# A change to a kernel

A Trainium2 kernel in Tile. Each change is traced through the code before it is run; then its result is given, and at the end why.

## The inputs

From the reference program:

~~~python
D_MODEL = 1024
BATCH = 1
SEQ = 2048
DEPTH = 1
N_META = 16
D_SSD = D_MODEL
SSD_HEAD_DIM = 64
SSD_HEADS = D_SSD // SSD_HEAD_DIM
SSD_GROUPS = 4
SSD_STATE = 128
SSD_CONV_K = 4
SSD_CHUNK = 128
SSD_CONV_DIM = D_SSD + 2 * SSD_GROUPS * SSD_STATE
GLA_HEADS = 4
GLA_DK = D_MODEL // 2
GLA_DV = D_MODEL
GLA_HEAD_K = GLA_DK // GLA_HEADS
GLA_HEAD_V = GLA_DV // GLA_HEADS
GLA_GATE_RANK = 16
GLA_GATE_TEMP = 16.0
GLA_CHUNK = 64
N_BRANCH = 2
D_BRANCH = D_MODEL
IN_WIDTHS = (
    D_SSD,
    SSD_CONV_DIM,
    SSD_HEADS,
    GLA_DK,
    GLA_DK,
    GLA_DV,
    GLA_DV,
    GLA_GATE_RANK,
    N_BRANCH * D_MODEL,
)
N_IN = sum(IN_WIDTHS)
EPS = 1e-6
kernel_name = "hybrid_ssd_gla_gated_merge"
_drawn_inputs = setup_inputs
def setup_inputs(seed: int = 0) -> dict:
    key = jax.random.key(seed)
    ks = jax.random.split(key, 16)
    f32 = jnp.float32
    nrm = jax.random.normal
    x = nrm(ks[0], (BATCH, SEQ, D_MODEL), f32)
    meta_tokens = nrm(ks[1], (N_META, D_MODEL), f32)
    norm_w = 1.0 + 0.02 * nrm(ks[2], (DEPTH, D_MODEL), f32)
    w_in = nrm(ks[3], (DEPTH, D_MODEL, N_IN), f32) * D_MODEL ** -0.5
    conv_w = nrm(ks[4], (DEPTH, SSD_CONV_K, SSD_CONV_DIM), f32) * SSD_CONV_K ** -0.5
    conv_b = 0.02 * nrm(ks[5], (DEPTH, SSD_CONV_DIM), f32)
    dt_init = jnp.exp(jax.random.uniform(ks[6], (DEPTH, SSD_HEADS), f32,
                                         minval=math.log(1e-3), maxval=math.log(1e-1)))
    dt_bias = dt_init + jnp.log(-jnp.expm1(-dt_init))
    a_log = jnp.log(jax.random.uniform(ks[7], (DEPTH, SSD_HEADS), f32, minval=1.0, maxval=16.0))
    d_skip = 1.0 + 0.1 * nrm(ks[8], (DEPTH, SSD_HEADS), f32)
    ssd_norm_w = 1.0 + 0.02 * nrm(ks[9], (DEPTH, D_SSD), f32)
    gla_gate_w2 = nrm(ks[10], (DEPTH, GLA_GATE_RANK, GLA_DK), f32) * GLA_GATE_RANK ** -0.5
    gla_gate_b = 0.5 * nrm(ks[11], (DEPTH, GLA_DK), f32)
    gla_norm_w = 1.0 + 0.02 * nrm(ks[12], (DEPTH, GLA_HEAD_V), f32)
    w_branch = nrm(ks[13], (DEPTH, N_BRANCH, D_BRANCH, D_MODEL), f32) * D_BRANCH ** -0.5
    w_out = nrm(ks[14], (DEPTH, D_MODEL, D_MODEL), f32) * D_MODEL ** -0.5
    final_norm_w = 1.0 + 0.02 * nrm(ks[15], (D_MODEL,), f32)
    return {"x": x, "meta_tokens": meta_tokens, "norm_w": norm_w, "w_in": w_in,
            "conv_w": conv_w, "conv_b": conv_b, "dt_bias": dt_bias, "a_log": a_log,
            "d_skip": d_skip, "ssd_norm_w": ssd_norm_w, "gla_gate_w2": gla_gate_w2,
            "gla_gate_b": gla_gate_b, "gla_norm_w": gla_norm_w, "w_branch": w_branch,
            "w_out": w_out, "final_norm_w": final_norm_w}
def setup_inputs(seed=0):
    import zlib
    import numpy as np
    out = dict(_drawn_inputs(seed))
    spreads = {}
    factors = {'norm_w': 3.013,
     'conv_b': 19.448,
     'ssd_norm_w': 200.0,
     'gla_norm_w': 106.192,
     'final_norm_w': 23.433,
     'd_skip': 62.073}
    for name, (base, spread) in spreads.items():
        noise = np.random.default_rng([zlib.crc32(name.encode()), seed]).standard_normal(out[name].shape)
        drawn = base * np.exp(spread * noise) if base else spread * noise
        out[name] = __import__('jax').numpy.asarray(drawn.astype(out[name].dtype))
    for name, factor in factors.items():
        out[name] = (out[name] * factor).astype(out[name].dtype)
    return out
~~~

## The kernel

This version passes the check below. Parts that the changes do not touch are left out, as marked.

~~~python
from contextlib import ExitStack, nullcontext
from itertools import chain
import concourse.bass as bass
import concourse.tile as tile
from concourse import mybir
from concourse._compat import with_exitstack
F32 = mybir.dt.float32
F32R = mybir.dt.float32r
BF16 = mybir.dt.bfloat16
U8 = mybir.dt.uint8
AF = mybir.ActivationFunctionType
ALU = mybir.AluOpType
P = 128
D = 1024
KT = 8
META = 16
BLK = 512
NCH = BLK // P
SG = 4
GH = 4
# ... lines 21 to 29 left out
LATE_G = 2
# ... lines 31 to 35 left out
T_GLA = 16
T_GATE = 32
@with_exitstack
def trunk_kernel(ctx: ExitStack, tc: tile.TileContext, xm, xmt, w_feat, w_tok, w_v3, w_zm, w_br, w_o,
# ... lines 40 to 42 left out
    nblk = seq // BLK
    cnt = [0]
    def mk(pool, shape, dt, tag, **kw):
        cnt[0] += 1
        return pool.tile(shape, dt, tag=tag, name=f"{tag}_{cnt[0]}", **kw)
    base = ctx.enter_context(tc.tile_pool(name="base", bufs=1))
    wdram = ctx.enter_context(tc.tile_pool(name="wdram", bufs=1, space=bass.MemoryType.DRAM))
# ... lines 50 to 52 left out
    def left(name):
        return wdram.tile([P, BLK], F32, tag=name, name=name, bufs=1)
    u_left = [[left(f"u_{b}_{kt}") for kt in range(KT)] for b in range(nblk)]
    y_left = [[[left(f"y{n}_{b}_{kt}") for kt in range(KT)] for b in range(nblk)] for n in range(2)]
    HB = BLK // 2
    UNIT = 2 * BLK
    nsb = seq // UNIT
    def make_sums(pool, tag, nb, braw, sums, j, c, store):
        cs = slice(c * HB, (c + 1) * HB)
        pair = [mk(pool, [P, 512], F32, tag, bufs=nb).rearrange("p (i c) -> p i c", i=2) for _ in range(2)]
        for r, (k, t) in zip((t[:, i] for t in pair for i in range(2)), ((0, 1), (0, 0), (1, 1), (1, 0))):
# ... lines 64 to 69 left out
        for dst, src in zip(sums, pair):
            store.dma_start(dst[j][:, :, cs], src)
    def new_sums(name):
        return [[wdram.tile([P, 2, BLK], F32, tag=f"{name}_t{i}_{j}", name=f"{name}_t{i}_{j}", bufs=1)
                 for j in range(4)] for i in range(2)]
    def braw_u(s):
        return lambda k, t: u_left[2 * s + t][k]
    def braw_y(n, s):
        return lambda k, t: y_left[n][2 * s + t][k]
    def braw_o(k, t):
        return w_o[t, :, k * BLK:(k + 1) * BLK]
# ... lines 81 to 96 stand in the diff
    uodd = inputs.enter_context(tc.tile_pool(name="uodd", bufs=KT))
    wpool = inputs.enter_context(tc.tile_pool(name="wpool", bufs=3))
    first = ctx.enter_context(ExitStack())
    def pool1(name, bufs):
        return first.enter_context(tc.tile_pool(name=name, bufs=bufs, side="right"))
    bpool, wk, sm, const = pool1("bpool", 1), pool1("wk", 2), pool1("sm", 4), pool1("const", 1)
    mk(bpool, [P, 8], F32, "pad")
    mk(spool, [P, 16], F32, "pad", bufs=1)
    pj = ctx.enter_context(tc.tile_pool(name="pj", bufs=3, space=bass.MemoryType.PSUM))
    pt = ctx.enter_context(tc.tile_pool(name="pt", bufs=3, space=bass.MemoryType.PSUM))
    pc = ctx.enter_context(tc.tile_pool(name="pc", bufs=2, space=bass.MemoryType.PSUM))
    def act_tile(dt=F32):
        return mk(wk, [P, 64 + BLK], dt, "act", bufs=NACT)
# ... lines 110 to 125 left out
    ones_t = mk(wk, [P, P], F32, "bt")
    nc.vector.memset(ones_t, 1.0)
    nc.scalar.activation(ones_r, ones_t, AF.Copy)
    s_ssd = const.tile([P, SG, 256], F32, name="s_ssd")
    s_gla = const.tile([P, GH, 256], F32, name="s_gla")
    tails = const.tile([P, 16, 3], F32, name="tails")
    nc.vector.memset(tails, 0.0)
    PAIRS = ("z12", "z3v0", "v12")
# ... lines 134 to 138 left out
    def load_w(key, src, off=0):
        if key in ready:
            return ready.pop(key)
        n = src.shape[-1]
        hl = whl_tile(off)[:, :, :n]
        if key in kept:
            nc.sync.dma_start(hl.bitcast(F32), kept[key])
        else:
            save(2)
            raw = raws.pop(key) if key in raws else load_raw(src)
            split_at[:] = [nc.scalar.activation(hl[:, 0], raw, AF.Copy)]
            with tc.issue_after(first_rows[0].ins) if key == "zm_0" else nullcontext():
                nc.gpsimd.tensor_tensor(hl[:, 1], raw, hl[:, 0].bitcast(F32), op=ALU.subtract)
            kept[key] = wdram.tile([P, 2, n], F32, tag="k_" + key, name="k_" + key, bufs=1)
            unsaved.append([(kept[key], hl.bitcast(F32))])
        return hl[:, 0], hl[:, 1]
    def load_half(i, j, q):
        cs = slice(j * 256, (j + 1) * 256)
        hl = whl_tile()
        save(2)
# ... lines 159 to 163 left out
        unsaved.append([])
        for k in range(2):
            key = f"{PAIRS[i]}_{2 * q + k}"
            if key not in kept:
                kept[key] = wdram.tile([P, 2, 512], F32, tag="k_" + key, name="k_" + key, bufs=1)
            unsaved[-1].append((kept[key][:, :, cs], hl[:, :, k * 256:(k + 1) * 256].bitcast(F32)))
# ... lines 170 to 175 left out
    def save(n):
        while len(unsaved) > n:
            for pair in unsaved.pop(0):
                nc.sync.dma_start(*pair)
    def accum(ps, stat, mov, first, last, **kw):
        (sh, sl), (mh, ml) = stat, mov
        nc.tensor.matmul(ps, sh, mh, start=first, stop=False, **kw)
        nc.tensor.matmul(ps, sh, ml, start=False, stop=False, **kw)
        nc.tensor.matmul(ps, sl, mh, start=False, stop=last, **kw)
    def proj_feat(key, src, segs, moving, part=(0, 1), pss=None, off=0):
# ... lines 186 to 194 left out
    def proj_tok(key, src, u, starts, banks, width=256, per=2, sub=None, pieces=2, off=0):
# ... lines 196 to 305 left out
    for _ in fetch_u(0):
# ... lines 307 to 318 left out
    hgw = const.tile([P, 2], F32, name="hgw")
    nc.vector.tensor_scalar(hgw, gla_w, 0.5, None, op0=ALU.mult)
# ... lines 321 to 354 left out
        o.zs, o.feats, o.vt, o.qk, o.gs = {}, {}, {}, {}, {h: [] for h in range(GH)}
# ... lines 356 to 371 left out
        nc.scalar.activation(e, e, AF.Exp, scale=-1.0)
# ... lines 373 to 382 left out
        ps = bank(pt, "pt")
        nc.tensor.matmul(ps[:, :nck * NH], tri, x.rearrange("p c h -> p (c h)"), start=True, stop=True)
        nc.vector.tensor_copy(tkc[:, :nck].rearrange("p c h -> p (c h)"), ps[:, :nck * NH])
        ps = bank(pt, "pt")
# ... lines 387 to 398 left out
        ps = bank(pt, "pt")
# ... lines 400 to 404 left out
    def gates(o):
        m0, tt, chunks, g_all = o.m0, o.tt, o.chunks, o.g_all
        ast = (act_tile(F32R) if m0 else mk(wk, [P, BLK], F32R, "sq", bufs=NSQ))[:48, :tt]
        for a, n in ([(0, META), (m0, BLK)] if m0 else [(0, BLK)]):
            ps = bank(pt, "pt")
            for i, (ca, cn) in enumerate(chunks):
                if a <= ca < a + n:
                    nc.tensor.transpose(ps[:48, ca - a:ca - a + cn], o.alr[:cn, i], ident[:cn, :cn])
            nc.scalar.activation(ast[:, a:a + n], ps[:48, :n], AF.Copy)
            nc.vector.tensor_tensor(ast[:32, a:a + n], ps[:32, :n], ast[:32, a:a + n].bitcast(F32),
                                    op=ALU.subtract)
            nc.scalar.activation(ast[:16, a:a + n], ps[:16, :n], AF.Copy)
        yield
        if not m0:
            yield
        for h2 in range(0, GH, 2):
            gmt = mk(wk, [P, 2, 32 + BLK], F32, "tok4", bufs=NT4)
            for h in (h2, h2 + 1):
                gm = gmt[:, h % 2, :tt]
                gb = gate_b[:, h:h + 1]
                for i, (a, n) in enumerate(o.segs_all):
                    ps = bank(*((pj, "pj") if m0 and i == 0 else (pt, "pt")))
                    nc.tensor.matmul(ps[:, :n], w2[:, h * P:(h + 1) * P], ast[:, a:a + n],
                                     start=True, stop=True)
                    nc.vector.tensor_scalar(gm[:, a:a + n], ps[:, :n], gb, 0.0, op0=ALU.add, op1=ALU.min)
                    evicted[:] = [nc.scalar.activation(g_all[:, h, a:a + n], ps[:, :n], AF.Abs, bias=gb)]
                if m0 and h == 2:
                    yield
            ga = g_all[:, h2:h2 + 2, :tt]
            nc.scalar.activation(ga, ga, AF.Exp, scale=-1.0)
            nc.scalar.activation(ga, ga, AF.Ln, bias=1.0)
            yield
            for h in (h2, h2 + 1):
                def sums(h=h):
                    nc.vector.tensor_tensor(gmt[:, h % 2, :tt], gmt[:, h % 2, :tt], g_all[:, h, :tt], op=ALU.subtract)
                    for a, n in chunks:
                        nc.vector.tensor_tensor_scan(g_all[:, h, a:a + n], ones[:, :n], gmt[:, h % 2, a:a + n], 0.0,
                                                     op0=ALU.mult, op1=ALU.add)
                if m0:
                    put_off.append(sums)
                else:
                    sums()
                yield
            if m0 and not h2:
                yield
# ... lines 450 to 453 left out
        nc.vector.scalar_tensor_tensor(dst, dst, 1.0, ps, op0=ALU.add, op1=ALU.mult)
# ... lines 455 to 475 left out
        for c, ps in enumerate(pss):
# ... lines 477 to 481 left out
    def proj_z3v0(o):
        pss = four_banks(o)
        yield from proj_tok("z3v0", w_tok[1], o.u, o.starts + [0] * o.ci0, list(enumerate(pss)), 512, 1, 256, 4)
        o.zs[3] = z_tile()
        v_tiles(o, 0)
        for c, ps in enumerate(pss[:NCH]):
            gate_z(o.zs[3][:, c], ps[:, :256])
            split(*[t[:, c] for t in o.vt[0]], ps[:, 256:])
        if o.m0:
            nc.vector.tensor_copy(s_gla[:META, 0], pss[NCH][:META, 256:])
        yield
    def proj_v12(o):
        pss = four_banks(o)
        yield from proj_tok("v12", w_tok[2], o.u, o.starts + [0] * o.ci0, list(enumerate(pss)), 512, 1, pieces=4)
        for h in (1, 2):
            v_tiles(o, h)
        if o.b == nblk - 1:
            begin(gla_scan(o, LATE_G))
        for c, ps in enumerate(pss[:NCH]):
            for i in range(2):
                split(*[t[:, c] for t in o.vt[1 + i]], ps[:, i * 256:(i + 1) * 256])
        if o.m0:
            for i in range(2):
                nc.vector.tensor_copy(s_gla[:META, 1 + i], pss[NCH][:META, i * 256:(i + 1) * 256])
        yield
# ... lines 507 to 510 left out
        for r, ps in enumerate(pss):
# ... lines 512 to 541 left out
    def ssd_scan(o, g):
# ... lines 543 to 573 left out
        held, intra, pair = {}, {}, []
# ... lines 575 to 602 left out
        def off(c):
# ... lines 604 to 615 left out
            nc.vector.tensor_tensor(yt[:, c], yo.rearrange("p a c -> p (a c)"), yt[:, c], op=ALU.add)
        def inside():
            for c0 in range(0, NCH, 2):
# ... lines 619 to 625 left out
                nc.vector.tensor_tensor(yt[:, c0:c0 + 2], yt[:, c0:c0 + 2], py, op=ALU.add)
        def gate(cs):
            nc.vector.tensor_tensor(yt[:, cs], yt[:, cs], o.zs[g][:, cs], op=ALU.mult)
        def square(c):
            with behind() if m0 else nullcontext():
                jk = mk(wk, [P, 256], BF16, "junk", bufs=1)
# ... lines 632 to 642 left out
        gate(slice(0, NCH - 1))
# ... lines 644 to 647 left out
        gate(slice(NCH - 1, NCH))
# ... lines 649 to 651 left out
        for c in range(NCH):
            nc.scalar.activation(yt[:, c], yt[:, c], AF.Identity, scale=r[:, c:c + 1])
# ... lines 654 to 656 left out
        for j in range(2):
# ... lines 658 to 660 left out
            yo = mk(wk, [P, BLK], F32, "gg", bufs=4)
            nc.scalar.activation(yo, ps, AF.Identity, scale=hsw[:, 2 * g + j:2 * g + j + 1])
            nc.scalar.dma_start(y_left[0][o.b][2 * g + j], yo)
    def proj_qk(o, h):
        t0 = T_GLA + 4 * h
        qs = act_tile()
        ps, = proj_feat(f"g{t0}", w_feat[t0], o.segs_real, o.mov, off=o.woff)
        evicted[:] = [nc.scalar.activation(qs[:, :BLK], ps, AF.Copy, scale=QSCALE)]
        yield
        kf = act_tile()
        for ps, (a, n) in zip(proj_feat(f"g{t0 + 1}", w_feat[t0 + 1], o.segs_all, o.mov, off=o.woff), o.segs_all):
            evicted[:] = [nc.scalar.activation(kf[:, a:a + n], ps[:, :n], AF.Copy)]
        o.qk[h] = qs, kf
        yield
    def proj_v(o, h):
        v_tiles(o, h)
        pss, places = halves_of(pj, "pj")
        if o.m0:
            pv5 = bank(pt, "pt")
            places.insert(0, (2, pv5[:, :256]))
        key, src = ("v3", w_v3) if h == GH - 1 else (((h + 3) // 2, (h + 3) % 2), None)
        yield from proj_tok(key, src, o.u, [0] * o.ci0 + o.starts, places, off=0 if o.m0 else 48)
        if o.b == nblk - 1:
            begin(gla_scan(o, h, True))
        if o.m0:
            nc.scalar.activation(s_gla[:META, h], pv5[:META, :256], AF.Copy)
        for r, ps in enumerate(pss):
            split(*[t[:, 2 * r:2 * r + 2].rearrange("p c f -> p (c f)") for t in o.vt[h]], ps)
        yield
    def gla_gates(o, h):
        t0 = T_GLA + 4 * h
        gs = o.gs[h]
        for j in range(2):
            args = f"g{t0 + 2 + j}", w_feat[t0 + 2 + j], o.segs_real, o.mov
            if o.b == nblk - 1 and h == GH - 1 and j:
                pss = proj_feat(*args, part=(0,))
                yield
                ps, = proj_feat(*args, part=(1,), pss=pss)
            else:
                ps, = proj_feat(*args, off=o.woff)
            gg = mk(wk, [P, BLK], F32, "gg", bufs=4)
            nc.scalar.activation(gg, ps, AF.Tanh, scale=0.5)
            nc.vector.scalar_tensor_tensor(gg, gg, 1.0, ps, op0=ALU.add, op1=ALU.mult)
            gs.append(gg)
            yield
    def beside_64(tag):
        t = mk(wk, [P, 64 + BLK], F32R, tag, bufs=2)
# ... lines 708 to 714 stand in the diff
        k = kf[:, m0:tt]
        grc = gr.rearrange("p (c t) -> p c t", t=P)
        kd = act_tile()
        gl = mk(sm, [P, NCH + 1], F32, "gl")
        with behind() if m0 else nullcontext():
            nc.scalar.activation(gl[:, :NCH], grc[:, :, P - 1], AF.Copy, scale=ITEMP)
            if m0:
                nc.scalar.activation(gl[:, NCH:], gf[:, META - 1:META], AF.Copy, scale=ITEMP)
        if m0:
            nc.scalar.activation(kd[:, :META], gf[:, :META], AF.Exp, scale=-ITEMP, bias=gl[:, NCH:])
        for c in range(NCH):
            cs = slice(m0 + c * P, m0 + (c + 1) * P)
            nc.scalar.activation(kd[:, cs], gf[:, cs], AF.Exp, scale=-ITEMP, bias=gl[:, c:c + 1])
        nc.vector.tensor_tensor(kd[:, :tt], kd[:, :tt], kf[:, :tt], op=ALU.mult)
# ... lines 729 to 731 left out
        nc.scalar.activation(qg, gr, AF.Exp, scale=ITEMP)
        nc.vector.tensor_tensor(qg, qg, q, op=ALU.mult)
        xa = mk(wk, [P, 2, 64], F32, "xa", bufs=1)
        kqs = {}
        def level_in(half):
# ... lines 737 to 742 left out
            ex = mk(wk, [P, BLK], F32, "sq", bufs=NSQ)
            kq = mk(wk, [P, BLK], F32, "kq", bufs=NKQ)
# ... lines 745 to 748 left out
            nc.scalar.activation(ev[:, :, 0], ev[:, :, 0], AF.Exp, scale=-ITEMP)
            nc.scalar.activation(ev[:, :, 1], ev[:, :, 1], AF.Exp, scale=ITEMP)
# ... lines 751 to 756 left out
        held = {}
        def levels_out(*some):
            pl = {}
            for half in some:
# ... lines 761 to 763 left out
                kq = kqs.pop(half)
# ... lines 765 to 771 left out
            for half, p in pl.items():
                if half == 64:
                    xo = held["far"] = mk(wk, [P, 2, 64], F32, "c1", bufs=NC1)
                    nc.scalar.activation(xo, p, AF.Copy)
                elif half == 32:
                    nc.scalar.activation(xa, p, AF.Copy)
                else:
                    mi = msk[:, LEVELS.index(half), :64].unsqueeze(1).to_broadcast([P, 2, 64])
# ... lines 780 to 783 left out
        if m0:
            ps = bank(pt, "pt")
            nc.tensor.transpose(ps[:META, :P], kd[:, :META], ident)
            btm = mk(wk, [P, P], F32, "bt")
            nc.scalar.activation(btm[:META], ps[:META, :P], AF.Copy)
        kdt = []
        def turn_keys():
# ... lines 791 to 793 left out
            kdt.extend(beside_64("kdt") for _ in range(2))
            split(*[t.rearrange("p c t -> p (c t)") for t in kdt], ps)
        if not last:
# ... lines 797 to 805 left out
        nc.scalar.activation(pn, pn, AF.Exp, scale=ITEMP)
# ... lines 807 to 810 left out
        pd = mk(wk, [P, BLK], F32, "sq", bufs=NSQ)
        nc.vector.tensor_tensor(pd, q, k, op=ALU.mult)
        parts = []
        for src, n, tg, nb in ((pn.rearrange("p r b o -> p (r b o)"), 256, "c1", NC1), (pd, BLK, "sq", NSQ)):
            hl = [mk(wk, [P, n], F32R, tg, bufs=nb) for _ in range(2)]
            split(*hl, src)
            parts.append((hl, n))
# ... lines 818 to 827 left out
        if last:
            turn_keys()
        att = mk(wk, [P, NCH, P], F32, "sq", bufs=NSQ)
# ... lines 831 to 835 left out
        for hl, n in parts:
# ... lines 837 to 839 left out
            sums_.append(ps)
        near = sums_[0][:, :256].rearrange("p (r t) -> p r t", t=P)
        for rows, on in quads:
            nc.vector.copy_predicated(xa[rows], msk[rows, len(LEVELS), :64].unsqueeze(1).to_broadcast([64, 2, 64]),
                                      near[rows, :, on])
        for rows, on in quads:
# ... lines 846 to 850 left out
        atp = [beside_64("atp") for _ in range(2)]
        split(*[t[:, 0::2] for t in atp], att[:, 0::2])
        yield
        ps = bank(pt, "pt")
# ... lines 855 to 857 left out
        def advance(c0):
# ... lines 859 to 861 left out
            for i in range(2):
                c = c0 + i
                states.append(mk(wk, [P, 256], F32, "c1", bufs=NC1) if c < NCH - 1 else s_gla[:, h])
                nc.vector.scalar_tensor_tensor(states[c + 1], states[c], egl[:, c:c + 1], inc[:, i],
                                               op0=ALU.mult, op1=ALU.add)
# ... lines 867 to 869 left out
        ot = mk(wk, [P, NCH, 256], F32, "ot", bufs=1)
        ssq = mk(sm, [P, 4], F32, "ssq")
        for c0 in range(0, NCH, 2):
            two = range(c0, c0 + 2)
            po = bank(pc, "pc").rearrange("p (c f) -> p c f", c=2)
            for i, c in enumerate(two):
# ... lines 876 to 880 left out
            for i, c in enumerate(two):
                jk = mk(wk, [P, 256], BF16, "junk", bufs=1)
                nc.scalar.activation(jk, ot[:, c], AF.Square, accum_out=ssq[:, c:c + 1])
            yield
        with tc.issue_after(summed[-1].ins) if o.b == nblk - 1 and h == GH - 1 and summed else nullcontext():
            r = rstd_of(ssq, 4, 1.0 / 256)
        for c in range(NCH):
            scaled[:] = [nc.scalar.activation(ot[:, c], ot[:, c], AF.Identity, scale=r[:, c:c + 1])]
        yield
        if o.b == nblk - 1 and h == GH - 1:
            yield
        for j in range(2):
# ... lines 893 to 902 stand in the diff
    def step():
        running.extend(begun)
        begun.clear()
        for gen in list(running) if len(running) < 2 or not lastly else list(running)[::-1]:
            if next(gen, running) is running:
                running.remove(gen)
        while put_off:
            with tc.issue_after(convd[-1].ins):
                put_off.pop()()
    def beside_unit(key):
        for j in range(4):
# ... lines 914 to 939 stand in the diff
        loaded = []
        for n in range(KT + 1):
            if n < KT:
                raw = mk(wpool, [P, 512], F32, "wr", bufs=NWR)
                nc.sync.dma_start(raw, u_left[0][n])
                loaded.append(raw)
            if n:
                t = u_tile(0)[:, :, :BLK]
                split(t[:, 0], t[:, 1], loaded[n - 1])
                early_b[1 + (n - 1) // 4, (n - 1) % 4] = t
            yield
    ordered = ExitStack()
    ordered.enter_context(tc.manual_schedule(engines={mybir.EngineType.PE, mybir.EngineType.SP}))
    for b in range(nblk):
        o = new_block(b, next_u[b])
# ... lines 955 to 969 stand in the diff
                late_constants()
        save(0)
    inputs.close()
    def pool2(name, bufs, **kw):
        return ctx.enter_context(tc.tile_pool(name=name, bufs=bufs, reuse_waits="tile", **kw))
    bpl = {6: pool2("bops6", 4)}
    rpl = pool2("raws", 1)
    apl = pool2("aops", 6)
    bt_raws = {"early": (rpl, "br0", 2)}
    g_left = [[left(f"g_{b}_{i}") for i in range(16)] for b in range(nblk)]
    p_left = [[left(f"p_{b}_{d}") for d in range(KT)] for b in range(nblk)]
    m_left = [[wdram.tile([P, 4, BLK], F32, tag=f"m_{b}_{j}", name=f"m_{b}_{j}", bufs=1) for j in range(2)]
              for b in range(nblk)]
    class Stage:
        def __init__(self, name, key, npairs, araw, fetch, use):
            self.name, self.npairs, self.araw, self.fetch, self.use = name, npairs, araw, fetch, use
            self.braw, self.sums = sums[key]
            self.b, self.braws, self.a, self.araws, self.ps, self.snap = {}, {}, {}, {}, {}, {}
        def load_b(self, p, j):
# ... lines 989 to 991 left out
            if p in (7, 5, 3, 4) and self is stages[0]:
# ... lines 993 to 995 left out
            pool, tag, nb = bt_raws["early" if "all" not in bt_raws or (4 * PS.index(p) + j) % 3 == 2 else "all"]
# ... lines 997 to 1016 left out
        def sum_a(self, n):
            a11, a21, a22, a12 = self.araws.pop(n)
            s1, s2, s4 = [mk(rpl, [P, 4, P], F32, "as", bufs=NAS) for _ in range(3)]
            nc.gpsimd.tensor_tensor(s1, a21, a22, op=ALU.add)
# ... lines 1021 to 1023 left out
            self.a[n].update({3: s4, 4: a22, 5: s1, 6: s2, 7: a21})
        def sum_first(self, n):
            a11, a21, a22, a12 = self.araws[n]
            s1, s2 = [mk(rpl, [P, 4, P], F32, "as", bufs=NAS) for _ in range(2)]
            nc.gpsimd.tensor_tensor(s1, a21, a22, op=ALU.add)
            summed[:] = [nc.gpsimd.tensor_tensor(s2, s1, a11, op=ALU.subtract)]
            self.a[n].update({4: a22, 5: s1, 6: s2})
# ... lines 1031 to 1034 left out
        def sum_third(self, n, s2):
            a12 = self.araws.pop(n)[3]
# ... lines 1037 to 1039 left out
        def prep_a(self, n, p):
            src = self.a[n][p]
            t = mk(apl, [P, 2, 4, P], F32R, "a")
            with tc.issue_after(scaled[-1].ins) if n < 2 and p == 6 and self is stages[0] else nullcontext():
# ... lines 1044 to 1046 left out
        def product(self, n, p, early=False):
            key, pool, tag = {1: ("a", pj, "pj"), 6: ("a",) * 3, 5: ("a",) * 3, 3: ("a",) * 3, 2: ("c", pc, "pc"),
                              7: ("b", pt, "pt"), 4: ("b",) * 3}[p]
            if p in (1, 2, 7):
                self.ps[n, key] = bank(pool, tag)
            ps = self.ps[n, key]
            a = self.a[n][p]
            if (self, n, p) == order[-1]:
                for c in (slice(0, HB), slice(HB, BLK)):
# ... lines 1056 to 1059 left out
                    self.use(n, *DONE[p], ps, None, c)
# ... lines 1061 to 1069 left out
            if p in DONE:
                key, sn = {2: ("c", 1), 5: ("b", 5), 4: ("b", 6), 3: ("a", None)}[p]
                self.use(n, *DONE[p], self.ps[n, key], self.snap.get((n, sn)))
        def snapshot(self, n, p, early=False):
# ... lines 1074 to 1076 left out
            self.snap[n, p] = sn
    latest, later, order = [], [], []
    DONE = {2: (0, 0), 5: (1, 1), 4: (1, 0), 3: (0, 1)}
    stores = []
    def store(dst, src):
        stores.append((dst, src))
    def io():
        return mk(opl, [P, BLK], F32, "io", bufs=8)
    def total(ps, snap):
        if snap is None:
            return ps
# ... lines 1088 to 1101 stand in the diff
            d, b = 2 * n + i, 2 * s + t
            th = io()
            nc.sync.dma_start(th, g_left[b][nb * 8 + d])
            part = None
            if nb:
                part = io()
                nc.sync.dma_start(part, p_left[b][d])
            got[n, i, t] = th, part
        def use(n, i, t, ps, snap):
            d, b = 2 * n + i, 2 * s + t
            th, part = got.pop((n, i, t))
            x = total(ps, snap)
            nc.vector.scalar_tensor_tensor(th, th, 1.0, x, op0=ALU.add, op1=ALU.mult)
            if nb == 0:
                store(p_left[b][d], th)
            else:
                nc.vector.tensor_tensor(part, part, th, op=ALU.add)
                store(m_left[b][d // 4][:, d % 4], part)
        return Stage(f"br{nb}{s}", ("b", nb, s), 4,
                     lambda n, i, j: w_br[nb * 8 + 2 * n + i, :, j * BLK:(j + 1) * BLK].rearrange(
                         "p (k c) -> p k c", c=P), fetch, use)
    def out_stage():
        fns, res, ssq, at_once, unfinished = [], {}, {}, [], []
        def fetch(n, i, t):
            r0 = (2 * n + i) * P
            r = res[n, i, t] = io()
            nc.sync.dma_start(r, xm[META + r0:META + r0 + P, t * BLK:(t + 1) * BLK])
            if t and len(fns) < 2:
                for hf in range(2):
                    fns.append(mk(opl, [P, BLK], F32, "br", bufs=4))
                    nc.sync.dma_start(fns[hf], fnw[:, hf * BLK:(hf + 1) * BLK].to_broadcast([P, BLK]))
        def use(n, i, t, ps, snap, cols=None):
            r = res[n, i, t]
            if snap is not None and n >= seq // (2 * P) - 2:
                nc.vector.scalar_tensor_tensor(r, snap, 0.5, r, op0=ALU.mult, op1=ALU.add)
            else:
                ps = total(ps, snap)
# ... lines 1139 to 1145 left out
            latest[:] = [nc.vector.scalar_tensor_tensor(r[:, c], ps[:, c], 0.5, r[:, c], op0=ALU.mult, op1=ALU.add)]
            squared = nc.scalar.activation(jk[:, c], r[:, c], AF.Square, accum_out=q[:, k:k + 1])
            row = n, i, t
            if row == at_once[-1] or (first and (n, i) in [w[:2] for w in at_once[1:]]):
# ... lines 1150 to 1153 left out
                if k == 2:
                    with tc.issue_after(squared.ins):
                        finish(*unfinished.pop())
                    last = nc.vector.scalar_tensor_tensor(q[:, 0:1], q[:, 2:3], 1.0 / D, q[:, 0:1],
                                                          op0=ALU.mult, op1=ALU.add)
                    nc.gpsimd.tensor_tensor(q[:, 0:1], q[:, 0:1], mhalf[:, 0:1], op=ALU.pow)
                    with tc.issue_after(last.ins):
                        nc.vector.tensor_tensor(r[:, c], r[:, c], fns[t][:, c], op=ALU.mult)
                    finish(*row)
            elif row in at_once:
                scale(*row)
                if row == at_once[-2]:
                    unfinished.append(row)
                else:
                    finish(*row)
        def mean(q):
            nc.vector.tensor_tensor(q[:, 0:1], q[:, 0:1], q[:, 1:2], op=ALU.add)
            nc.vector.tensor_scalar(q[:, 0:1], q[:, 0:1], 1.0 / D, EPS, op0=ALU.mult, op1=ALU.add)
        def scale(n, i, t):
# ... lines 1173 to 1175 left out
        def finish(n, i, t):
            r0 = (2 * n + i) * P
            q = ssq[n, i][:, 0:1]
            early, late = res[n, i, 1 - t], res[n, i, t]
            if (n, i, t) in at_once[1:]:
                nc.scalar.activation(early, early, AF.Identity, scale=q)
                if (n, i, t) == at_once[-1]:
                    nc.vector.tensor_scalar(late, late, q, None, op0=ALU.mult)
                else:
                    nc.vector.scalar_tensor_tensor(late, late, q, fns[t], op0=ALU.mult, op1=ALU.mult)
            else:
                for o, fn in ((early, fns[1 - t]), (late, fns[t])):
                    nc.vector.scalar_tensor_tensor(o, o, q, fn, op0=ALU.mult, op1=ALU.mult)
            for hf, o in ((1 - t, early), (t, late)):
                store(out[r0:r0 + P, hf * BLK:(hf + 1) * BLK], o)
# ... lines 1191 to 1193 left out
        for i, (n, p) in enumerate(out_order):
            row = n, *DONE.get(p, (0, 0))
            if p in (3, 4) and i + 4 < len(out_order):
                later.append((i + 1, lambda row=row: behind(scale, *row)))
                later.append((i + 3, lambda row=row: behind(finish, *row)))
            elif p in (3, 4):
                at_once.append(row)
        return Stage("out", ("o",), seq // (2 * P),
                     lambda n, i, j: m_left[(2 * n + i) // 4][j][:, :, (2 * n + i) % 4 * P:((2 * n + i) % 4 + 1) * P],
                     fetch, use)
    PS = (1, 2, 6, 7, 5, 3, 4)
    def pairs_of(npairs, last=False):
        return [(n + i, p) for n in range(0, npairs, 2)
                for p in (PS[:5] + (4, 3) if last and n == npairs - 2 else PS) for i in range(2)]
    out_order = pairs_of(seq // (2 * P), True)
    stages = []
    for s in range(nsb):
        stages += [gate_stage(s), branch_stage(s, 0), branch_stage(s, 1)]
    stages.append(out_stage())
    begins = []
    for st in stages:
        begins.append(len(order))
        order += [(st, *np) for np in (out_order if st is stages[-1] else pairs_of(st.npairs))]
# ... lines 1217 to 1219 left out
    def at(pos, fn):
        pos = max(pos, -1)
        todo.setdefault(int(pos // 1), []).append((pos, fn))
    for i, (st, n, p) in enumerate(order):
        if p == 1 and i >= NEARLY:
            pos = i - LOAD + (n % 2)
            at(pos, lambda st=st, n=n: st.load_a(n))
            at(pos + (3 if i < 28 else 0), lambda st=st, n=n: st.sum_a(n))
    for si, st in enumerate(stages):
        for q in range(0 if si else 12, 28):
            p, j = PS[q // 4], q % 4
            pos = begins[si] - 12 + 0.8 * q if si else {3: -0.5, 4: 5.5, 5: 6.5, 6: 8.5}[q // 4]
            at(pos - (4 if si else 0.1 if q < 16 else 3), lambda st=st, p=p, j=j: st.load_b(p, j))
            at(pos, lambda st=st, p=p, j=j: st.prep_b(p, j))
    for i, (st, n, p) in enumerate(order):
        if i >= NEARLY:
            at(i - AHEAD if i >= AHEAD + NEARLY else -0.95 + 0.1 * i, lambda st=st, n=n, p=p: st.prep_a(n, p))
        if p in DONE:
# ... lines 1238 to 1245 stand in the diff
                    def gen():
                        yield from make_sums(opl, "io", 8, *sums[key], j, c, nc.scalar)
                    g = gen()
                    for k in range(3):
                        at(pos + 2 * k, lambda: next(g, None))
                begin_sums()
    def run(i):
        for _, fn in sorted(todo.get(i, []), key=lambda e: e[0]):
            fn()
    def flush(due):
        for dst, src in due:
            nc.scalar.dma_start(dst, src)
    st = stages[0]
    st.b.update(early_b)
    second = {}
    def first_sums(n):
        st.sum_first(n)
        second[n] = st.a[n][6]
    for n in range(2):
        at(-0.5, lambda n=n: st.sum_second(n))
        at(0, lambda n=n: st.sum_third(n, second[n]))
    def b_ops(j):
        st.load_b(6, j)
        st.prep_b(6, j)
    def early(n, p):
        st.product(n, p, True)
        flush(stores)
        stores.clear()
    between = {
        0: [lambda: st.load_a(0), lambda: st.load_a(1), lambda: st.load_b(6, 0), lambda: st.load_b(6, 1)],
        1: [],
        2: [lambda: st.prep_a(0, 1), lambda: st.prep_a(1, 1), lambda: first_sums(0), lambda: first_sums(1)],
        3: [lambda: early(0, 1), lambda: st.prep_a(0, 2)],
        4: [lambda: early(1, 1), lambda: st.prep_a(1, 2)],
        5: [lambda: early(0, 2), lambda: st.prep_b(6, 0), lambda: st.load_b(6, 2)],
        6: [lambda: early(1, 2), lambda: st.prep_b(6, 1), lambda: st.load_b(6, 3)],
        7: [lambda: st.prep_a(0, 6), lambda: st.prep_b(6, 2)],
        8: [lambda: st.prep_b(6, 3), lambda: early(0, 6), lambda: st.prep_a(1, 6)],
# ... lines 1284 to 1296 left out
    bpl.update({p: pool2(f"bops{p}", 4, side="right") for p in (7, 5, 3, 4)})
    opl, spl = pool2("outs", 1, side="right"), pool2("small", 4, side="right")
    bt_raws["all"] = opl, "br", 4
    for n in range(2):
        st.snapshot(n, 6)
# ... lines 1302 to 1304 left out
    for i, (st, n, p) in enumerate(order):
# ... lines 1306 to 1308 left out
        if i >= NEARLY:
            due, stores[:] = stores[:], []
            st.product(n, p)
            flush(due)
        run(i)
    early, late = stores[-2:]
    for (dst, src), q in zip(stores[:-2] + [late, early], [nc.sync] * (len(stores) - 1) + [nc.scalar]):
        q.dma_start(dst, src)
    run_out.close()
def _layout(inputs):
# ... lines 1319 to 1338 left out
    w_feat = tiles(np.concatenate(feat, axis=1), P)
# ... lines 1340 to 1376 left out
def kernel(**inputs):
# ... lines 1378 to 1382 left out
    for name, a in _layout(inputs).items():
        a = _np.ascontiguousarray(a)
        arrays[f"in_{name}"] = a
        args.append(nc.dram_tensor(f"in_{name}", a.shape, mybir.dt.from_np(a.dtype), kind="ExternalInput").ap())
    shape = inputs["x"].shape
    args.append(nc.dram_tensor("out_h", shape[1:], F32, kind="ExternalOutput").ap())
# ... lines 1389 to 1392 left out
~~~

## The check

Each version is built for the chip and then run in the instruction-level simulator with its race detector on. The run must end, and the outputs must be finite and agree with the reference within bounds. A version can fail by a data race, a semaphore race, a deadlock, NaN or inf, wrong values, a read of memory that it has not written, or a refusal by the build. The simulator fills memory that was never written with NaN and refuses most reads of bytes that still belong to an earlier tile. Tile gives a tile its slot at its first write; tiles of one tag take their slots in the order in which the code first writes them, while other ready work may be reordered; a deadlock over slots is found when the kernel is built.

## Change 1, to the kernel above

~~~diff
--- before.py
+++ after.py
@@ -81,16 +81,12 @@
     sums = {**{("g", s): (braw_u(s), new_sums(f"gate{s}")) for s in range(nsb)},
             **{("b", n, s): (braw_y(n, s), new_sums(f"br{n}{s}")) for n in range(2) for s in range(nsb)},
             ("o",): (braw_o, new_sums("out"))}
-    beside = {(1, 0): ("o",), (1, 4): ("g", 0)}
-    late = []
-    for s in range(nsb):
-        b = 2 * s + 2
-        if b < nblk:
-            beside.update({(b, 0): ("b", 0, s), (b, 4): ("b", 1, s)})
-        else:
-            late += [("b", 0, s), ("b", 1, s)]
-        if 0 < s:
-            beside[b - 1, 0] = ("g", s)
+    assert nblk == 4
+    beside = {(1, 0): ("o",), (1, 20): ("g", 0), (2, 6): ("b", 0, 0), (3, 0): ("g", 1)}
+    GATED_LATE = (tuple(range(GH)), (0, 1))
+    def gated_late(b, h):
+        return h in GATED_LATE[b // 2]
+    o_left = {(b, i): left(f"o_{b}_{i}") for b in range(nblk) for i in range(2 * GH) if gated_late(b, i // 2)}
     ueven = ctx.enter_context(tc.tile_pool(name="ueven", bufs=KT))
     inputs = ctx.enter_context(ExitStack())
     spool = inputs.enter_context(tc.tile_pool(name="spool", bufs=2))
@@ -708,7 +704,10 @@
         return t[:, 16:16 + BLK].rearrange("p (c t) -> p c t", t=P)
     def gla_scan(o, h, last=False):
         m0, tt = o.m0, o.tt
-        (qs, kf), gs = o.qk[h], o.gs[h]
+        qs, kf = o.qk[h]
+        gated = gated_late(o.b, h)
+        dst = [o_left[o.b, 2 * h + j] if gated else y_left[1][o.b][2 * h + j] for j in range(2)]
+        gs = o.gs[h]
         gf = o.g_all[:, h, :tt]
         gr = gf[:, m0:]
         q = qs[:, :BLK]
@@ -893,10 +892,14 @@
             ps = bank(pt, "pt")
             for c in range(NCH):
                 nc.tensor.transpose(ps[:, c * P:(c + 1) * P], ot[:, c, j * P:(j + 1) * P], ident)
-            nc.vector.scalar_tensor_tensor(gs[j], ps, hgw[:, j:j + 1], gs[j], op0=ALU.mult, op1=ALU.mult)
+            if gated:
+                gs.append(mk(wk, [P, BLK], F32, "gg", bufs=4))
+                nc.scalar.activation(gs[j], ps, AF.Identity, scale=hgw[:, j:j + 1])
+            else:
+                nc.vector.scalar_tensor_tensor(gs[j], ps, hgw[:, j:j + 1], gs[j], op0=ALU.mult, op1=ALU.mult)
         yield
         for j in range(2):
-            nc.scalar.dma_start(y_left[1][o.b][2 * h + j], gs[j])
+            nc.scalar.dma_start(dst[j], gs[j])
     running, begun, lastly, put_off = [], [], [], []
     def begin(gen):
         begun.append(gen)
@@ -914,26 +917,33 @@
             for c in range(2):
                 yield from make_sums(wpool, "wr", NWR, *sums[key], j, c, nc.scalar)
                 yield
+    SSD_AT = ((6, 12, 18, 24),) + ((6, 11, 17, 22),) * 3
+    GLA_AT = ((27, 32, 37, 42), (26, 31, 36, 41), (26, 31, 37, 43), (26, 31))
+    GATES_AT = (6, 7, 7, 7)
+    NEXT_AT = (20, 20, 22, 24)
+    PIECES = (40, 40, 44, 45)
+    carried = []
     def enter(pieces, o):
         b = o.b
-        total = 6 * (SG + GH) + (b == nblk - 1)
-        for n in range(total + 1):
-            i, r = divmod(n, 6)
-            if r == 0:
-                if i == 1 and b == 0:
-                    begin(gates(o))
-                if 0 < i <= SG:
-                    begin(ssd_scan(o, i - 1))
-                elif i > SG and not (b == nblk - 1 and i - SG > LATE_G):
-                    begin(gla_scan(o, i - SG - 1))
-                if (b, i) in beside:
-                    begin(beside_unit(beside[b, i]))
-            if b and n == 7:
+        total = PIECES[b]
+        for n in range(total + 1 if b == nblk - 1 else total):
+            if n == GATES_AT[b] and b == 0:
                 begin(gates(o))
-            if n == 6 * SG + (3 if b else 0):
+            if n in SSD_AT[b]:
+                begin(ssd_scan(o, SSD_AT[b].index(n)))
+            if carried and n == carried[0][0]:
+                begin(gla_scan(*carried.pop(0)[1]))
+            if n in GLA_AT[b]:
+                begin(gla_scan(o, GLA_AT[b].index(n)))
+            if (b, n) in beside:
+                begin(beside_unit(beside[b, n]))
+            if n == GATES_AT[b] and b:
+                begin(gates(o))
+            if n == NEXT_AT[b]:
                 begin(fetch_u(b + 1) if b + 1 < nblk else first_b())
             if n < total:
                 yield next(pieces)
+        carried.extend((at - total, (o, h)) for h, at in enumerate(GLA_AT[b]) if at >= total)
         assert next(pieces, pieces) is pieces
     early_b, summed, scaled = {}, [], []
     def first_b():
@@ -955,15 +965,15 @@
         last = b == nblk - 1
         if b == 0:
             pieces = chain(proj_zm(o), proj_conv(o, 0), *[p for g in range(1, SG) for p in (proj_z(o, g), proj_conv(o, g))],
-                           *[p for h in range(GH) for p in (proj_qk(o, h), proj_v(o, h), gla_gates(o, h))])
+                           *[p for h in range(GH) for p in (proj_qk(o, h), proj_v(o, h))])
         else:
             heads = ([proj_qk(o, 3), proj_v(o, 3), gla_gates(o, 2), gla_gates(o, 3)] if last
+                     else [proj_qk(o, 3), proj_v(o, 3)] if gated_late(b, 2)
                      else [gla_gates(o, 2), proj_qk(o, 3), proj_v(o, 3), gla_gates(o, 3)])
             pieces = chain(proj_zm(o), proj_conv(o, 0), proj_conv(o, 1), proj_z12(o), proj_conv(o, 2), proj_conv(o, 3),
-                           proj_z3v0(o), proj_qk(o, 0), gla_gates(o, 0), proj_qk(o, 1), gla_gates(o, 1),
-                           proj_qk(o, 2), proj_v12(o), *heads)
+                           proj_qk(o, 0), proj_z3v0(o), proj_qk(o, 1), proj_qk(o, 2), proj_v12(o), *heads)
         for n, _ in enumerate(enter(pieces, o)):
-            if n >= 6 * SG + 4 and last and not lastly:
+            if n >= 28 and last and not lastly:
                 lastly.append(1)
             step()
             if (b, n) == (0, 1):
@@ -1088,14 +1098,32 @@
         nc.vector.tensor_tensor(snap, snap, ps, op=ALU.add)
         return snap
     def gate_stage(s):
+        heads = GATED_LATE[s]
+        got = {}
+        def head(n):
+            return heads[n - 4] if 4 <= n < 4 + len(heads) else None
+        def mix(n):
+            return n if n < 4 else n - len(heads)
+        def weights(n, i, j):
+            t = T_GATE + 2 * mix(n) + i if head(n) is None else T_GLA + 4 * head(n) + 2 + i
+            return w_feat[t, :, j * BLK:(j + 1) * BLK].rearrange("p (k c) -> p k c", c=P)
+        def fetch(n, i, t):
+            if head(n) is not None:
+                y = got[n, i, t] = io()
+                nc.sync.dma_start(y, o_left[2 * s + t, 2 * head(n) + i])
         def use(n, i, t, ps, snap):
             x = total(ps, snap)
-            th = io() if snap is None else snap
+            if head(n) is None:
+                th = io() if snap is None else snap
+                nc.scalar.activation(th, x, AF.Tanh, scale=0.5)
+                store(g_left[2 * s + t][2 * mix(n) + i], th)
+                return
+            y, th = got.pop((n, i, t)), io()
             nc.scalar.activation(th, x, AF.Tanh, scale=0.5)
-            store(g_left[2 * s + t][2 * n + i], th)
-        return Stage(f"gate{s}", ("g", s), 8,
-                     lambda n, i, j: w_feat[T_GATE + 2 * n + i, :, j * BLK:(j + 1) * BLK].rearrange(
-                         "p (k c) -> p k c", c=P), lambda n, i, t: None, use)
+            nc.vector.scalar_tensor_tensor(th, th, 1.0, x, op0=ALU.add, op1=ALU.mult)
+            nc.gpsimd.tensor_tensor(y, y, th, op=ALU.mult)
+            store(y_left[1][2 * s + t][2 * head(n) + i], y)
+        return Stage(f"gate{s}", ("g", s), 8 + len(heads), weights, fetch, use)
     def branch_stage(s, nb):
         got = {}
         def fetch(n, i, t):
@@ -1238,8 +1266,10 @@
             at(i - 2, lambda st=st, n=n, p=p: st.fetch(n, *DONE[p]))
     for i, fn in later:
         at(begins[-1] + i, fn)
-    for key, st in zip(late, (stages[0], stages[-4])):
-        i, end = begins[stages.index(st)] + 9, begins[stages.index(st) + 1] - 16
+    later_sums = [(("b", 0, 1), 9, 54)]
+    for s in range(nsb):
+        later_sums.append((("b", 1, s), begins[3 * s] + 7 * (4 + len(GATED_LATE[s])) + 4, begins[3 * s + 2] - 20))
+    for key, i, end in later_sums:
         for j in range(4):
             for c in range(2):
                 def begin_sums(key=key, j=j, c=c, pos=i + (end - i) * (2 * j + c) / 8):
~~~

### Trace

1. The hunks, in order.
 - `beside`, `late` become a fixed `beside`, `GATED_LATE`, and `o_left` (DRAM tiles of `[P, BLK]`).
 - `gla_scan`: `dst` picks `o_left` or `y_left[1]`; `gs` may start empty.
 - Scan tail: gated heads allocate two "gg" tiles and use a ScalarE `Identity`; the store goes to `dst[j]`.
 - `enter`: explicit start tables, `PIECES`, `carried`.
 - Piece chains: gate projections removed for gated heads; `proj_qk(o, 0)` moves before `proj_z3v0`.
 - `gate_stage`: extra row pairs for gated heads, new `fetch` and `use` ("io" tiles, VectorE, GpSimd).
 - `later_sums`: new keys and positions for three sets of sums.

2. Which heads are gated? `GATED_LATE[b // 2]` gives heads 0-3 for blocks 0 and 1, and heads 0, 1 for blocks 2 and 3. `o_left` therefore holds 8+8+4+4 = 24 tiles. The removed `gla_gates` must match: block 0 drops four; block 1 has `gated_late(1, 2)` true and drops four; block 2 keeps `gla_gates(o, 2)` and `gla_gates(o, 3)`; block 3 keeps the same two. They agree, so `gs[j]` is filled either by `gs.append(gg)` in `gla_gates` or by the new `gs.append(...)`, never by both.

3. Do the piece counts meet `assert next(pieces, pieces) is pieces`? The old totals were 48, 48, 48, 49. `proj_qk` and an ordinary `gla_gates` yield twice each. Removing 8, 8, 4, 4 yields gives 40, 40, 44, 45, which is `PIECES`. The split gate in block 3 (head 3) is kept, so its extra yield is too.

4. Positions for blocks 1-3. The old scan spacing fits zm 2, each conv 4, z12 4, z3v0 4, v12 4, qk 2, v3 2, and these sum to the totals. That split is an inference from totals, since `proj_tok` and `proj_conv` are left out. It gives zm 0-1, conv0 2-5, conv1 6-9, z12 10-13, conv2 14-17, conv3 18-21, qk0 22-23, z3v0 24-27, qk1 28-29, qk2 30-31, v12 32-35. In block 1 then come qk3 36-37 and v3 38-39.

5. `begin` runs before piece n, and `step()` after it. SSD scans at 6, 11, 17, 22 first run after pieces 6, 11, 17, 22, so their conv outputs exist. Does scan 3, begun at 22, reach `o.zs[g]` before `o.zs[3] = z_tile()` at piece 27? It must pass five steps before `gate(slice(0, NCH - 1))`. The start was 24 with z3v0 ending at 25 before, so the margin shrinks. The yields between are left out; the gate sits late in the function, after `off` and `inside`. This stays open, as a risk rather than a finding.

6. GLA scans. Block 0 has qk/v per head at 24-27, 28-31, 32-35, 36-39 and scans at 27, 32, 37, and 42, which is carried to n = 2 of block 1. Block 1: 26, 31, 36, with 41 carried to n = 1. Block 2: qk3 is at 38-39, v3 at 40-41, the last scan at 43, and the total is 44. `o.qk[h]`, read at a scan's first step, is set in each case. Head 0 in blocks 1-3 starts at 26, one piece before `o.vt[0]` is made, but V enters only after several yields. Head 1 starts at 31, and v12 ends at 35; the same late use applies, though the exact yields are left out.

7. Is a carried scan lost or started twice? `carried.extend` runs when the generator is exhausted, after the last yield; the next `enter` pops when `n == carried[0][0]`. Block 3 has starts 26 and 31 only, and heads 2 and 3 start in `proj_v12` and `proj_v`. Every head starts once.

8. "gg" slots, four. In block 2, `gla_gates(o, 2)` holds two from 36-37 and `gla_gates(o, 3)` takes two at 42-43; the gated scan of head 1, begun at 31, takes two at its end. Could scan 1 hold slots that head 3 needs? Its tiles are released by their own DMA from the ScalarE queue, which needs no later matmul. Conversely, if it came after gate 3 it would wait for scan 2's stores, with two of three "pt" banks held; PE runs in written order under `manual_schedule`, so such a wait could matter. The scan's step count is left out. The old cadence had gg2 (third pair, 40-41) after scan 0 (begun 30), so roughly ten steps per scan fits, which puts scan 1's end near 41. No cycle is shown.

9. `fetch_u` now has 20 steps left in blocks 0 and 1 (20 to 39) and 22 in block 2, against 24 in block 0 and 21 in blocks 1 and 2 before. Its length is left out; `first_b` takes nine steps. The "o" unit and ("g", 0) overlap from n = 20; `NWR` is left out, so the "wr" slots cannot be totalled.

10. Gate-stage indices. For s = 0 there are 12 pairs: n 0-3 mix, 4-7 heads 0-3, 8-11 mix 4-7. For s = 1 there are 10: n 4-5 are heads 0-1, and 6-9 map to 4-7. `2 * mix(n) + i` reaches 15, within `g_left`. `T_GLA + 4 * head(n) + 2 + i` reaches 31, the same tile `gla_gates` used, with `"p (k c) -> p k c"`. Both counts are even, as `pairs_of` needs.

11. Values. Old: (tanh(x/2)+1)·x · hgw · ps. New: `o_left` holds hgw · ps; `use` forms (tanh(x/2)+1)·x and multiplies by `y`. The two are equal. The VectorE op has at most one PSUM input (`x`). GpSimd sees only the SBUF tiles `y` and `th`, so the Trainium skill's PSUM page rule that GpSimd cannot touch PSUM holds. ScalarE reads PSUM and writes SBUF with a `[P, 1]` scale, which is legal.

12. Order of `y_left[1]`. Starts are 0, 84, 112, 140, 210, 238, 266. Stage 0 heads end at order index 55; their stores flush at 56. Sums ("b", 1, 0) start at 60, step by 4, and finish at 92, before the branch loads B at 112 - 12 - 4 = 96. For s = 1, heads end at 140 + 42 - 1 = 181, flush at 182; sums run 186 to 218; the load is at 222. Tile tracks the DRAM tiles, so the trace order is the dependency order.

13. All seven sums keys are made once: "o", ("g", 0), ("b", 0, 0), ("g", 1) in `beside`; ("b", 0, 1), ("b", 1, 0), ("b", 1, 1) in `later_sums`. ("g", 1) at block 3 reads `u_left[3]`, fetched during block 2.

14. "io" slots, eight. During `product(i)`: y of i-1 (store pending), i and i+1, plus `th`, make 4, and one sums pair makes 6. At spacing 4 the old pair's last step is registered before the new pair's first, and the sort is stable, so pairs do not overlap. Past 84 and 210 the sums run beside `branch_stage(s, 0)`, where `part` is None, so only `th` is added. This closes.

15. Weighing. No printed line gives a fault. The riskiest new access is the read of `y_left[1]` by the ("b", 1, s) sums, closed by `begins[3 * s] + 7 * (4 + len(GATED_LATE[s])) + 4`. What remains is schedule pressure: scan 3 against `zs[3]`, and a slot deadlock in "act", "wr" or "gg", where counts are left out. The forecast is a pass, with deadlock the likeliest alternative.

Verdict before the run: it passes the check (chance of passing: 73 in 100).

### Result

The version deadlocked.

~~~text
DeadlockException: Deadlock detected!
Tile whl_2086_11956 (needed by I-11957, InstDMACopy from kernel.py::141) is waiting for a slot of tag 'whl' of pool 'wpool' (bufs=4); all of that tag's slots are held by whl_2017_11651, whl_2027_11698, whl_2029_11716, whl_2085_11954.
If the tiles on a line above must be live at the same time, raise bufs= for their tag or give some of them another tag.
  line 1419, in kernel: with tile.TileContext(nc, schedule_with_timeline_sim=True) as tc:
~~~

## Trying a fix

The message names `whl_2086_11956`, written by the kept-key DMA of `load_w`; `whl_2085_11954` directly precedes it. Tiles 2027 and 2029 lie 18 instructions apart, which likely fits a first load of half a weight and its 12 matmuls. The change removed head 2's gates from blocks 0 and 1, so `gla_gates(o, 2)` in block 2 loads `g26`, `g27` first. `save(2)` followed by an append leaves three unsaved tiles, likely 2017, 2027, 2029. `proj_qk(o, 3)` and `proj_v(o, 3)` then load kept keys, a path without `save`. Likely `v3` loads two weights before their matmuls: 2085 takes the fourth slot and 2086 blocks the in-order SP queue ahead of the owed saves. A repair can write those saves before a kept load; doing it in `load_w` covers every such order without more slots.

~~~diff
--- before.py
+++ after.py
@@ -139,4 +139,5 @@
         hl = whl_tile(off)[:, :, :n]
         if key in kept:
+            save(0)
             nc.sync.dma_start(hl.bitcast(F32), kept[key])
         else:
~~~

The owed saves now precede each kept load on SP. They wait only for splits already written, so the three tiles can be released, and 2085 and 2086 find slots as in the version before the change, where blocks 1 to 3 owed nothing. No tile is added. The load of `g30` and `g31` ends block 2 and is followed by the existing `save(0)`. The open risk is a later slot cycle in "gg" or "wr" that this deadlock hid. Chance of passing: 72 in 100.

The patched version passed the check.

The run confirms that writing the owed stores before each kept load clears the deadlock and that no other fault shows; the patched version was not run on a chip. It does not confirm the half-weight loads, the adjacent `v3` loads or the empty `unsaved` in blocks 1 to 3, which rest on left-out lines. The patch cures the order for the check. It gives up only holding back stores across kept loads; whether `save(1)` would do is untested.

## Why change 1 failed

The rule is that on a queue that runs in written order, an instruction that waits for a slot may not stand ahead of the instruction that releases it. It comes from `manual_schedule` for `SP`, from the two branches of `load_w` and from the message. Before change 1, block 0 ran all `gla_gates`, so every gate key was new there, and the `save(0)` at the end of the block wrote the stores before any later block reloaded a gate weight.

On a chip. The build stops while the instructions are being ordered, so no program exists and nothing reaches a chip.

On a chip. The build stops while the instructions are being ordered, so no program exists and nothing reaches a chip.

The trace in hindsight. Step 2 checked only that `gs[j]` is filled once. It listed block 2 keeping `gla_gates(o, 2)` and `gla_gates(o, 3)` while blocks 0 and 1 drop theirs, but never asked where `kept` is first filled. Step 9 looked at "wr" alone, and step 15 left "whl" out of the slots at risk.

The assumption was that a weight's first load may move freely. The printed `if key in kept` branch had no `save`, `save(2)` leaves two entries pending before another is appended, and `PE` and `SP` are ordered; together these show that reloads in block 2 run with stores still owed. The count of 4 stands only in the message; the printed default of `wpool` is `bufs=3`, so the deadlock itself could not be counted out beforehand.

Step 15's forecast of a pass was false; its likeliest alternative, a deadlock, was right in kind but named other tags. Its other risk, scan 3 against `zs[3]`, was untouched by the patch, and the patched version passed with it.

To carry over. When a change moves a weight's first use into a block whose other loads hit a cache, follow the deferred store: check that it is written on the ordered queue before any reload that may need its slot.
